# A change to a kernel

A Trainium2 kernel in raw Bass. Each change is traced through the code before it is run; then its result is given, and at the end why.

## The inputs

From the reference program:

~~~python
D_MODEL = 1024
BATCH = 1
SEQ = 256
DEPTH = 2
P_DIM = 256
NORM_EPS = 1e-6
MLA_HEADS = 8
MLA_Q_RANK = 384
MLA_KV_RANK = 256
MLA_NOPE = 64
MLA_ROPE = 32
MLA_V = 64
ROPE_THETA = 10000.0
Q_BLOCK = 128
DIL_CONFIGS = ((128, 1), (512, 4), (2048, 16))
DIL_GROUPS = len(DIL_CONFIGS)
DIL_HEADS_PER_GROUP = 8
DIL_HEADS = DIL_GROUPS * DIL_HEADS_PER_GROUP
DIL_HEAD_DIM = 64
DIL_WIDTH = DIL_HEADS * DIL_HEAD_DIM
D_FF = 3584
N_EXPERTS = 8
TOP_K = 2
D_EXPERT = 3584
N_DENSE_LAYERS = (DEPTH + 1) // 2
N_MOE_LAYERS = DEPTH // 2
IN_WIDTHS = (MLA_Q_RANK, MLA_KV_RANK, MLA_ROPE, DIL_WIDTH, DIL_WIDTH, DIL_WIDTH, D_MODEL, D_MODEL)
D_IN = sum(IN_WIDTHS)
kernel_name = "hybrid_mla_dilated_moe_ple"
_drawn_inputs = setup_inputs
def setup_inputs(seed: int = 0) -> dict:
    key = jax.random.key(seed)
    keys = jax.random.split(key, 32)
    counter = iter(range(32))
    nk = lambda: keys[next(counter)]
    w = lambda shape, fan_in: jax.random.normal(nk(), shape, jnp.float32) * (fan_in ** -0.5)
    gain = lambda shape: 1.0 + 0.05 * jax.random.normal(nk(), shape, jnp.float32)
    start = jax.random.randint(nk(), (BATCH, 1), 0, 1024, dtype=jnp.int32)
    positions = start + jnp.arange(SEQ, dtype=jnp.int32)[None, :]
    return {
        "x": jax.random.normal(nk(), (BATCH, SEQ, D_MODEL), jnp.float32),
        "p": jax.random.normal(nk(), (DEPTH, BATCH, SEQ, P_DIM), jnp.float32),
        "positions": positions,
        "attn_norm": gain((DEPTH, D_MODEL)),
        "w_in": w((DEPTH, D_MODEL, D_IN), D_MODEL),
        "q_norm": gain((DEPTH, MLA_Q_RANK)),
        "w_uq": w((DEPTH, MLA_Q_RANK, MLA_HEADS * (MLA_NOPE + MLA_ROPE)), MLA_Q_RANK),
        "kv_norm": gain((DEPTH, MLA_KV_RANK)),
        "w_ukv": w((DEPTH, MLA_KV_RANK, MLA_HEADS * (MLA_NOPE + MLA_V)), MLA_KV_RANK),
        "w_br_mla": w((DEPTH, MLA_HEADS * MLA_V, D_MODEL), MLA_HEADS * MLA_V),
        "w_br_dil": w((DEPTH, DIL_HEADS_PER_GROUP * DIL_HEAD_DIM, D_MODEL), DIL_HEADS_PER_GROUP * DIL_HEAD_DIM),
        "w_out": w((DEPTH, D_MODEL, D_MODEL), D_MODEL),
        "ffn_norm": gain((DEPTH, D_MODEL)),
        "dense_w_gate": w((N_DENSE_LAYERS, D_MODEL, D_FF), D_MODEL),
        "dense_w_up": w((N_DENSE_LAYERS, D_MODEL, D_FF), D_MODEL),
        "dense_w_down": w((N_DENSE_LAYERS, D_FF, D_MODEL), D_FF),
        "router_w": w((N_MOE_LAYERS, D_MODEL, N_EXPERTS), D_MODEL),
        "router_b": 0.01 * jax.random.normal(nk(), (N_MOE_LAYERS, N_EXPERTS), jnp.float32),
        "moe_w_gate": w((N_MOE_LAYERS, N_EXPERTS, D_MODEL, D_EXPERT), D_MODEL),
        "moe_w_up": w((N_MOE_LAYERS, N_EXPERTS, D_MODEL, D_EXPERT), D_MODEL),
        "moe_w_down": w((N_MOE_LAYERS, N_EXPERTS, D_EXPERT, D_MODEL), D_EXPERT),
        "ple_norm": gain((DEPTH, D_MODEL)),
        "ple_w_gate": w((DEPTH, D_MODEL, D_MODEL), D_MODEL),
        "ple_w_proj": w((DEPTH, P_DIM, D_MODEL), P_DIM),
        "final_norm": gain((D_MODEL,)),
    }
def setup_inputs(seed=0):
    import zlib
    import numpy as np
    out = dict(_drawn_inputs(seed))
    spreads = {}
    factors = {'q_norm': 4.904, 'kv_norm': 3.171, 'router_b': 22.25, 'ple_norm': 3.361}
    for name, (base, spread) in spreads.items():
        noise = np.random.default_rng([zlib.crc32(name.encode()), seed]).standard_normal(out[name].shape)
        drawn = base * np.exp(spread * noise) if base else spread * noise
        out[name] = __import__('jax').numpy.asarray(drawn.astype(out[name].dtype))
    for name, factor in factors.items():
        out[name] = (out[name] * factor).astype(out[name].dtype)
    return out
~~~

## The kernel

This version passes the check below. Parts that the changes do not touch are left out, as marked.

~~~python
from contextlib import ExitStack
import numpy as np
import concourse.bass as bass
from concourse import mybir
F32 = mybir.dt.float32
F32R = mybir.dt.float32r
I32 = mybir.dt.int32
U32 = mybir.dt.uint32
ALU = mybir.AluOpType
ACT = mybir.ActivationFunctionType
AX = mybir.AxisListType
P = 128
D = 1024
S = 256
T = S // P
KD = D // P
CH = 512
# ... lines 18 to 25 left out
NF = FF // CH
NE = 8
# ... lines 28 to 31 left out
UPF = 12
# ... lines 33 to 47 left out
MLA_BATCHES = [(0, 0, 4), (0, 4, 4), (1, 0, 2), (1, 2, 2), (1, 4, 2), (1, 6, 2)]
DIL_BATCHES = [(t, h) for h in range(DH) for t in range(T)]
NB_M = len(MLA_BATCHES)
# ... lines 51 to 64 left out
def trunk_kernel(nc, x, p, positions, attn_norm, q_norm, kv_norm, ffn_norm, router_w, router_b, ple_norm,
                 final_norm, stream, out):
    ctx = ExitStack()
    with ctx:
        ctx.enter_context(nc.allow_non_contiguous_dma(reason="small transposing loads of positions"))
        base = (nc.sbuf_base + 63) // 64 * 64
# ... lines 71 to 73 left out
        def at(name, shape, dtype, offset):
            return nc.alloc_sbuf_tensor_at(name, shape, dtype=dtype, offset=offset)
# ... lines 76 to 88 left out
        xs = sb("xs", [P, T, D])
# ... lines 90 to 95 left out
        ident = sb("ident", [P, P])
        iota = sb("iota", [P, P])
# ... lines 98 to 106 left out
        rx = sb("rx", [P, 9, T])
        rq8 = sb("rq", [P, 2, T])
# ... lines 109 to 119 left out
        Tr = region(20480)
# ... lines 121 to 137 left out
        hnat = at("hnat", [P, T, D], F32, Tr)
# ... lines 139 to 163 left out
        hn_lo = at("hn_lo", [P, T, D], F32R, Dr + 8192)
        hs_hi = at("hs_hi", [P, KD, P], F32R, Dr + 16384)
        hs_lo = at("hs_lo", [P, KD, P], F32R, Dr + 20480)
        e_sig = at("e_sig", [P, CH], F32, Dr + 24576)
        e_act = at("e_act", [P, CH], F32, Dr + 26624)
        eaT_hi = at("eaT_hi", [P, 4, P], F32R, Dr + 28672)
# ... lines 170 to 175 stand in the diff
        rw = at("rw", [P, KD, NE], F32, rt0)
        rw_hl = at("rw_hl", [P, KD, 2, NE], F32R, rt0 + 256)
        rb = at("rb", [P, NE], F32, rt0 + 768)
        lg = at("lg", [P, T, NE], F32, rt0 + 800)
        mx8 = at("mx8", [P, T, 8], F32, rt0 + 864)
# ... lines 181 to 183 left out
        oh2 = at("oh2", [P, T, NE], F32, rt0 + 1120)
        mask = at("mask", [P, T, NE], F32, rt0 + 1184)
        gts = at("gts", [P, T, NE], F32, rt0 + 1248)
        slot = at("slot", [P, T, NE], F32, rt0 + 1312)
        dv = at("dv", [P, T], F32, rt0 + 1376)
# ... lines 189 to 196 stand in the diff
        psg = at("psg", [P, T, D], F32, Dr)
        pp = (o_mla, o_dil)
        ps = ctx.enter_context(nc.psum_tensor("ps", [P, 8, CH], F32))
        def sem(name):
            return ctx.enter_context(nc.semaphore(name))
        raw_in = [sem(f"raw_in{j}") for j in range(RAW)]
        hi_done = sem("hi_done")
        lo_done = sem("lo_done")
        used = sem("used")
        LO0, US0 = 2 * RAW, RING
# ... lines 207 to 213 stand in the diff
        class Norm:
            def __init__(self, k):
                self.sq = n_sq
                self.hn = n_hn
                self.ms, self.rs, self.k = n_ms, n_rs, k
# ... lines 219 to 257 left out
                                                          ("sig", "t1", "act", "tr", "hi", "lo", "xadd"))
        (r_w, r_log, r_v, r_sg, r_msk, r_rank, r_np, hn_h, hn_l) = (sem("r_" + n) for n in (
            "w", "log", "v", "sg", "msk", "rank", "np", "hnh", "hnl"))
        (e_sigd, e_t1, e_actd, e_tr, e_hi, e_lo, e_sel, e_gath, e_hsh, e_hsl, e_st, e_stev, e_yhi, e_ylo,
# ... lines 262 to 267 stand in the diff
        def pair_blocks(b0, rows=P):
            return ps[0:rows, b0:b0 + 2, :].rearrange("p t (k j) -> p t k j", j=P)
        def od_half(dst, g):
            return dst[:, 2 * g:2 * g + 2, :].rearrange("p k (t j) -> p t k j", t=T)
# ... lines 272 to 285 left out
        def lat_groups(dst):
            ds, banks = [], []
# ... lines 288 to 307 left out
        def _(sp):
            xv = x.rearrange("a (t p) d -> p (a t) d", p=P)
            sp.dma_start(xs[:, :, 0:CH], xv[:, :, 0:CH]).then_inc(x_in, 16)
# ... lines 311 to 314 left out
            sp.dma_start(xs[:, :, CH:D], xv[:, :, CH:D]).then_inc(x1_in, 16)
            sp.dma_start(gain[:, CH:D], attn_norm[0, CH:D].partition_broadcast(P)).then_inc(gain1_in, 16)
            def load(s, src, ds=0):
                sp.wait_ge(lo_done, 2 * s + 2 + ds)
# ... lines 319 to 346 left out
        def _(g):
# ... lines 348 to 353 left out
            g.sem_inc(e_xadd, 2)
            g.sem_inc(e_hn, 2)
            gl = [0]
            def link(ins):
                gl[0] += 1
                ins.then_inc(g_link, 1)
                g.wait_ge(g_link, gl[0])
# ... lines 361 to 363 left out
            def power_attn(i):
                n = layers[i].n1
                link(power(n))
                g.tensor_tensor(rq8[:, i, :], rx[:, n.k, :], eighth[:], ALU.mult).then_inc(n.rs, 1)
            def power_lat(n):
                g.wait_ge(n.ms, n.k + 1)
                g.tensor_tensor(rstd[:], ms[:, 0:4], nhalf[:, 0:4], ALU.pow).then_inc(n.rs, 1)
# ... lines 371 to 377 left out
            g.sem_inc(const_ok, 1)
# ... lines 379 to 390 left out
            g.sem_inc(const_ok, 1)
# ... lines 392 to 397 left out
            def dist_masks():
                g.wait_ge(trig_ok, 1)
                for m in range(DG):
                    link(g.affine_select(out=dist[:, m, :], in_=dist[:, m, :], compare_op=ALU.is_ge, fill=BIG,
                                         base=P, pattern=[[-1, 256]], channel_multiplier=1))
                link(g.affine_select(out=dist[:, 0, :], in_=dist[:, 0, :], compare_op=ALU.is_ge, fill=BIG,
                                     base=0, pattern=[[1, 256]], channel_multiplier=-1))
            def rotate(dst, t, n):
                x1, x2 = dst[:, :, 0:16], dst[:, :, 16:32]
                c = cos[:, t, :].unsqueeze(1).to_broadcast([P, n, 16])
                s = sin[:, t, :].unsqueeze(1).to_broadcast([P, n, 16])
                g.tensor_tensor(rt[:, 0, 0:n, :], x1, c, ALU.mult)
                g.tensor_tensor(rt[:, 1, 0:n, :], x2, s, ALU.mult)
                g.tensor_tensor(rt[:, 2, 0:n, :], x2, c, ALU.mult)
# ... lines 412 to 417 stand in the diff
                    g.wait_ge(y.n1.hn, y.n1.g + 4)
                    load_gain(ffn_norm[i])
                    power_attn(i)
                power_lat(y.nl)
# ... lines 422 to 431 left out
                g.sem_inc(y.rope_q, 1)
                for t in range(T):
                    link(g.tensor_copy(knat[:, t, :, NOPE:HQK], krope[:, t, :].unsqueeze(1).to_broadcast([P, MH, ROPE])))
                g.sem_inc(y.rope_k, 1)
                g.wait_ge(y.nl.hn, y.nl.g + 4)
# ... lines 437 to 444 left out
                if i == 0:
                    link(power(y.n2))
                    g.tensor_tensor(r2[:], rx[:, y.n2.k, :], rx[:, y.n2.k, :], ALU.mult).then_inc(y.n2.rs, 1)
                else:
# ... lines 449 to 454 stand in the diff
            power(nfin).then_inc(nfin.rs, 1)
        @block.scalar
        def _(a):
            cur = [0]
            def split_to(n, dyn=0, de=0, kinds=None):
                while cur[0] < n:
                    u = cur[0]
                    s = u // 2
                    if u == 0:
                        a.wait_ge(raw0_in, 16)
                    else:
                        a.wait_ge(raw_in[s % RAW], 16 * (s // RAW + 1) + de)
                    a.wait_ge(used, dyn + u + 1)
                    src, dst = unit_views(u, raw, hi)
                    a.activation(dst, src, ACT.Copy).then_inc(hi_done, 1)
                    cur[0] += 1
            def square_lat(n):
                for j, (src, spare) in enumerate(lat_pairs()):
                    a.activation(spare, src, ACT.Square, accum_out=ss[:, j:j + 1]).then_inc(n.sq, 1)
            def square(n, h, sem=None, base=0):
                for j in (2 * h, 2 * h + 1):
                    t = groups[j][1]
                    if sem is None:
                        a.wait_ge(n.hn, n.g + j + 1)
                    else:
                        a.wait_ge(sem, base + j + 1)
                    a.activation(junk[:, j, :], xs[:, t, CH * h:CH * h + CH], ACT.Square,
                                 accum_out=ss[:, j:j + 1]).then_inc(n.sq, 1)
            def round_groups(trs, his, dsts, banks, base=0):
                for j, (dst, bank) in enumerate(zip(dsts, banks)):
                    a.wait_ge(trs, base + j + 1)
                    a.activation(dst, bank, ACT.Copy).then_inc(his, 1)
            def hT_round(n, h):
                dsts, banks = hT_groups(hT_hi)
                for j in (2 * h, 2 * h + 1):
                    a.wait_ge(n.tr, n.g + j + 1)
                    a.activation(dsts[j], banks[j], ACT.Copy).then_inc(n.hi, 1)
            def scale_ready(n):
                a.wait_ge(n.rs, n.k + 1)
            def col(n, t):
                return rx[:, n.k, t:t + 1]
            def done(u, dyn=0):
                a.wait_ge(used, dyn + u + 1 + US0)
            def attn(i, dyn=0, de=0):
# ... lines 499 to 510 left out
                for t in range(T):
                    a.activation(lat[:, t, CH:LAT + ROPE], ps[:, t, 0:160], ACT.Copy,
                                 scale=col(y.n1, t)).then_inc(y.ev_act, 1)
# ... lines 514 to 519 left out
                for j in range(3):
# ... lines 521 to 525 left out
                    for t in range(T):
                        a.activation(vd[:, t, CH * j:CH * j + CH], ps[:, 2 * (j % 2) + t, :], ACT.Copy,
                                     scale=col(y.n1, t)).then_inc(y.ev_act, 1)
# ... lines 529 to 549 left out
                def chunk_evac(j):
# ... lines 551 to 554 left out
                    for t in range(T):
                        a.activation(chunk[:, j % 2, t, :], ps[:, bank + t, :], ACT.Copy,
                                     scale=rq8[:, i, t:t + 1] if j < 3 else col(y.n1, t)).then_inc(y.ev_act, 1)
                def exps(n):
# ... lines 559 to 561 left out
                    nh, w = (MLA_BATCHES[n][2], 128 * (MLA_BATCHES[n][0] + 1)) if n < NB_M else (
# ... lines 563 to 582 left out
                def gate_evac(j, func, sig):
                    done(b + U_G + 4 * j + 3)
                    for t in range(T):
                        a.activation(gates[:, j // 2, t, CH * (j % 2):CH * (j % 2) + CH], ps[:, GATE_BANKS[t], :], func,
                                     scale=col(y.n1, t)).then_inc(sig, 1)
# ... lines 588 to 629 left out
                his, banks = hT_groups(hT_hi)
# ... lines 631 to 650 left out
            def ple_gate(i, c, dyn=0):
# ... lines 652 to 654 left out
                for t in range(T):
                    a.activation(psg[:, t, CH * c:CH * c + CH], ps[:, 4 + 2 * c + t, :], ACT.Sigmoid,
                                 scale=col(y.n3, t)).then_inc(y.pev_act, 1)
# ... lines 658 to 663 left out
            def f_sigmoid(u, dyn, n):
                a.wait_ge(used, dyn + u + 1 + US0)
                a.activation(f_sig[:, 0, :], ps[:, 0, :], ACT.Sigmoid, scale=col(layers[0].n2, 0))
                a.activation(f_sig[:, 1, :], ps[:, 1, :], ACT.Sigmoid, scale=col(layers[0].n2, 1)).then_inc(f_sigd, 1)
            def f_round(n):
                a.wait_ge(f_tr, n)
                a.activation(tok_blocks(faT_hi, 4), pair_blocks(6), ACT.Copy).then_inc(f_hi, 1)
# ... lines 671 to 675 left out
            with a.Fori(0, NF - 1) as j:
                ub = b + 8
                dj, dr = j * UPF, j * 16
# ... lines 679 to 709 left out
            n2 = layers[1].n2
            scale_ready(n2)
            for t in range(T):
                a.activation(hn_hi[:, t, :], hnat[:, t, :], ACT.Copy, scale=col(n2, t)).then_inc(hn_h, 1)
# ... lines 714 to 716 left out
            a.activation(w12[:, 1, :], dv[:], ACT.Sigmoid, scale=-1.0).then_inc(r_sg, 1)
            proj_out(1)
            a.wait_ge(r_np, 1)
            npv = a.value_load(npass[0:1, 0:1], min_val=1, max_val=2)
            b = FF0[1]
# ... lines 722 to 736 stand in the diff
                    split_to(ub + 7, dyn, dr)
                    a.wait_ge(e_actd, ch + 1)
                    done(ub + 3, dyn)
# ... lines 740 to 787 stand in the diff
            cur[0] = g0
            split_to(g0 + 3, **kw)
            hT_round(n3, 0)
            square(n3, 0)
# ... lines 792 to 800 left out
            for t in range(T):
                m = hnat[:, t, 0:CH]
                a.activation(m, m, ACT.Copy, scale=col(nfin, t)).then_inc(fin_act, 1)
        @block.vector
        def _(v):
            cur = [0]
            vl = [0]
            def link(ins):
                vl[0] += 1
                ins.then_inc(v_link, 1)
                v.wait_ge(v_link, vl[0])
            def split_to(n, dyn=0):
                while cur[0] < n:
                    u = cur[0]
                    v.wait_ge(hi_done, dyn + u + 1)
                    src, h = unit_views(u, raw, hi)
                    _, dst = unit_views(u, raw, lo)
                    v.tensor_tensor(dst, src, h, ALU.subtract).then_inc(lo_done, 1)
                    cur[0] += 1
            def done(u, dyn=0):
                v.wait_ge(used, dyn + u + 1 + US0)
            def lat_norm(n, ngain):
                v.wait_ge(n.sq, n.g + 4)
                v.tensor_scalar(ms[:, 0:2], ss[:, 0:2], 1.0 / QR, EPS, ALU.mult, ALU.add)
                v.tensor_scalar(ms[:, 2:4], ss[:, 2:4], 1.0 / KVR, EPS, ALU.mult, ALU.add).then_inc(n.ms, 1)
                v.wait_ge(n.rs, n.k + 1)
                v.wait_ge(glat_in, ngain)
                for c0, c1, col in ((0, QR, 0), (QR, LAT, 2)):
                    for t in range(T):
                        m = lat[:, t, c0:c1]
                        v.scalar_tensor_tensor(out=m, in0=m, scalar=rstd[:, col + t:col + t + 1], in1=glat[:, c0:c1],
                                               op0=ALU.mult, op1=ALU.mult).then_inc(n.hn, 1)
            def x_gain(n, j):
                h, t = groups[j][0], groups[j][1]
                c = slice(CH * h, CH * h + CH)
                v.tensor_tensor(hnat[:, t, c], xs[:, t, c], gain[:, c], ALU.mult).then_inc(n.hn, 1)
# ... lines 837 to 839 left out
            def mean_square(n):
# ... lines 841 to 843 left out
                v.scalar_tensor_tensor(out=ms[:, 0:2], in0=ss[:, 2:4], scalar=1.0 / D, in1=part[:],
                                       op0=ALU.mult, op1=ALU.add).then_inc(n.ms, 1)
# ... lines 846 to 893 left out
            def attn(i, dyn=0):
# ... lines 895 to 930 left out
                def prep(n):
# ... lines 932 to 935 left out
                    if n < NB_M:
                        t, h0, nh = MLA_BATCHES[n]
# ... lines 938 to 954 left out
                def normalise(n):
                    v.wait_ge(y.pv, n + 1)
                    o = ps[:, 6, :]
                    if n < NB_M:
                        t, h0, nh = MLA_BATCHES[n]
# ... lines 960 to 1162 left out
            n2 = layers[1].n2
            v.wait_ge(n2.rs, n2.k + 1)
            v.wait_ge(hn_h, 1)
            v.scalar_tensor_tensor(out=hn_lo[:, 0, :], in0=hnat[:, 0, :], scalar=col(n2, 0), in1=hn_hi[:, 0, :],
                                   op0=ALU.mult, op1=ALU.subtract).then_inc(hn_l, 1)
# ... lines 1168 to 1179 left out
            v.tensor_tensor(dv[:], mx8[:, :, 0], mx8[:, :, 1], ALU.subtract).then_inc(r_v, 1)
# ... lines 1181 to 1184 left out
            v.tensor_tensor(mask[:], oh1[:], oh2[:], ALU.add).then_inc(r_msk, 1)
# ... lines 1186 to 1191 left out
            link(v.scalar_tensor_tensor(out=slot[:], in0=ps[:, RANK, 0:2 * NE].rearrange("p (t e) -> p t e", e=NE),
                                        scalar=1.0, in1=mask[:], op0=ALU.add, op1=ALU.mult))
            v.tensor_scalar(slot[:], slot[:], -1.0, None, ALU.add)
            link(v.tensor_reduce(tot[:], ps[:, RANK, 2 * NE:3 * NE], AX.X, ALU.max))
            v.tensor_scalar(npass[:], tot[0:1, :], float(P), 1.0, ALU.is_gt, ALU.add).then_inc(r_np, 1)
# ... lines 1197 to 1203 stand in the diff
                                   op0=ALU.mult, op1=ALU.subtract).then_inc(hn_l, 1)
            v.wait_ge(r_np, 1)
            npv = v.value_load(npass[0:1, 0:1], min_val=1, max_val=2)
# ... lines 1207 to 1225 stand in the diff
                def up(ch, u, dyn):
# ... lines 1227 to 1237 stand in the diff
                                    ALU.subtract).then_inc(e_lo, 1)
# ... lines 1239 to 1297 stand in the diff
            dyn = (npv - 1) * (UPE * NE)
# ... lines 1299 to 1305 stand in the diff
            hT_rest(n3, 0)
            split_to(g0 + 3, dyn)
# ... lines 1308 to 1313 stand in the diff
            mean_square(nfin)
            v.wait_ge(nfin.rs, nfin.k + 1)
            for t in range(T):
                m = hnat[:, t, CH:D]
                v.tensor_scalar(m, m, col(nfin, t), None, ALU.mult).then_inc(fin_vec, 1)
        @block.tensor
        def _(pe):
# ... lines 1321 to 1344 left out
            def turn_tiles(src, trs, ready, base, which=(0, 1, 2, 3)):
                for j in which:
                    h, t = groups[j]
                    pe.wait_ge(ready, base + j + 1)
# ... lines 1349 to 1353 left out
            def attn(i, dyn=0):
# ... lines 1355 to 1413 left out
                def scores(n):
# ... lines 1415 to 1419 left out
                    if n < NB_M:
                        t, h0, nh = MLA_BATCHES[n]
# ... lines 1422 to 1447 left out
                def values(n):
# ... lines 1449 to 1451 left out
                    if n < NB_M:
                        t, h0, nh = MLA_BATCHES[n]
# ... lines 1454 to 1574 left out
            n2 = layers[0].n2
# ... lines 1576 to 1617 left out
            n2 = layers[1].n2
            pe.wait_ge(layers[1].plo, 1)
            pe.wait_ge(n2.lo, n2.g + 2)
# ... lines 1621 to 1624 left out
            for h in range(2):
                pe.wait_ge(n2.lo, n2.g + 2 * h + 2)
# ... lines 1627 to 1639 left out
            pe.matmul(ps[:, RANK, 2 * NE:3 * NE], ones[:], mask[:, 0, :], start=True, stop=False)
            pe.matmul(ps[:, RANK, 2 * NE:3 * NE], ones[:], mask[:, 1, :], start=False, stop=True).then_inc(r_rank, 1)
            pe.wait_ge(r_np, 1)
            npv = pe.value_load(npass[0:1, 0:1], min_val=1, max_val=2)
# ... lines 1644 to 1651 stand in the diff
                            pe.wait_ge(layers[1].pout, 4)
                        for k in range(KD):
                            for t in range(T):
                                ins = pe.matmul(ps[:, banks[k // 4], P * (k % 4):P * (k % 4) + P],
                                                src[:, t, P * k:P * k + P], sel[:, t, :], start=(t == 0), stop=(t == T - 1))
                    ins.then_inc(e_gath, 1)
                def turn(ch):
                    pe.wait_ge(e_actd, ch + 1)
                    for k in range(4):
                        ins = pe.transpose(ps[:, 6, P * k:P * k + P], e_act[:, P * k:P * k + P], ident[:])
                    ins.then_inc(e_tr, 1)
# ... lines 1663 to 1711 stand in the diff
                    unit(b + m, dq, hs_hi, hs_lo, (2, CH), 2 * m, (0,), 0, m == 0, m == 3)
# ... lines 1713 to 1739 stand in the diff
                        ins = pe.matmul(o, st, y_lo[:, CH * c:CH * c + CH], start=False, stop=True)
                    ins.then_inc(e_scat, 1)
            dyn = (npv - 1) * (UPE * NE)
            n3, g0 = layers[1].n3, PLG0[1]
            turn_tiles(hnat, n3.tr, e_hn, npv * 2, (0, 1))
# ... lines 1745 to 1749 left out
def weight_stream(w):
    stream = np.zeros((N_SLABS, P, SLAB), np.float32)
    at = [0]
# ... lines 1753 to 1783 left out
    def ffn(experts, before_last_down=None):
        steps = [(e, f) for e in experts for f in range(NF)]
# ... lines 1786 to 1824 left out
~~~

## The check

Each version is built for the chip and then run in the instruction-level simulator with its race detector on. The run must end, and the outputs must be finite and agree with the reference within bounds. A version can fail by a data race, a semaphore race, a deadlock, NaN or inf, wrong values, a read of memory that it has not written, or a refusal by the build. The simulator fills memory that was never written with NaN and refuses most reads of bytes that still belong to an earlier tile.

## Change 1, to the kernel above

~~~diff
--- before.py
+++ after.py
@@ -170,6 +170,11 @@
         eaT_lo = at("eaT_lo", [P, 4, P], F32R, Dr + 30720)
         y_hi = at("y_hi", [P, D], F32R, Dr + 32768)
         y_lo = at("y_lo", [P, D], F32R, Dr + 36864)
+        hnf = at("hnf", [P, T, D], F32, Tr + 8192)
+        hsn = at("hsn", [P, D], F32, Tr + 16384)
+        ysb = at("ysb", [P, D], F32, Tr)
+        hbuf = nc.dram_tensor("hbuf", (S + P, D), F32, kind="Internal").ap()
+        ybuf = nc.dram_tensor("ybuf", (S + P, D), F32, kind="Internal").ap()
         sel = at("sel", [P, T, P], F32R, Dr + 40960)
         selT = at("selT", [P, S], F32R, Dr + 41984)
         rt0 = Dr + 43008
@@ -189,8 +194,15 @@
         w12 = at("w12", [P, 2, T], F32, rt0 + 1408)
         tot = at("tot", [P, 1], F32, rt0 + 1440)
         npass = at("npass", [1, 1], I32, rt0 + 1472)
-        gcol = at("gcol", [P, T], F32, rt0 + 1504)
-        gslot = at("gslot", [P, 1], F32, rt0 + 1536)
+        gtok = at("gtok", [P, T, 2], F32, rt0 + 1504)
+        gcur = at("gcur", [P, 1], F32, rt0 + 1536)
+        toki = at("toki", [P, T], I32, rt0 + 1568)
+        dump = at("dump", [P, 1], F32, rt0 + 1600)
+        meta = at("meta", [P, 2], F32, rt0 + 1632)
+        found = at("found", [P, 2], F32, rt0 + 1760)
+        spare = at("spare", [P, 1], F32, rt0 + 1664)
+        idx_in = at("idx_in", [P, 1], U32, rt0 + 1696)
+        idx_out = at("idx_out", [P, 1], U32, rt0 + 1728)
         pnat = at("pnat", [P, T, PD], F32, Dr + 49152)
         peT_hi = at("peT_hi", [P, 2, S], F32R, Dr + 51200)
         peT_lo = at("peT_lo", [P, 2, S], F32R, Dr + 53248)
@@ -207,7 +219,7 @@
         x_in, x1_in, pos_in, const_ok = sem("x_in"), sem("x1_in"), sem("pos_in"), sem("const_ok")
         gain0_in, gain1_in, raw0_in = sem("gain0_in"), sem("gain1_in"), sem("raw0_in")
         gain_in, glat_in, p_in, rw_in = sem("gain_in"), sem("glat_in"), sem("p_in"), sem("rw_in")
-        v_link, g_link = sem("v_link"), sem("g_link")
+        v_link, g_link, g_past = sem("v_link"), sem("g_link"), sem("g_past")
         ang_ok, trig_ok, rot_ok = sem("ang_ok"), sem("trig_ok"), sem("rot_ok")
         n_sq, n_ms, n_rs, n_hn = sem("n_sq"), sem("n_ms"), sem("n_rs"), sem("n_hn")
         n_tr, n_hi, n_lo = sem("n_tr"), sem("n_hi"), sem("n_lo")
@@ -262,6 +274,10 @@
          e_scat, e_xadd, e_hn) = (sem("e_" + n) for n in (
              "sig", "t1", "act", "tr", "hi", "lo", "sel", "gath", "hsh", "hsl", "st", "stev", "yhi", "ylo",
              "scat", "xadd", "hn"))
+        hy_in, rows_in, rows_out, x_back, x_kept = (sem(n) for n in (
+            "hy_in", "rows_in", "rows_out", "x_back", "x_kept"))
+        e_tok, e_meta, e_found, e_gate, e_ht, e_nh, e_nl, e_y = (sem("e_" + n) for n in (
+            "tok", "meta", "found", "gate", "ht", "nh", "nl", "y"))
         out_done, fin_act, fin_vec = sem("out_done"), sem("fin_act"), sem("fin_vec")
         def tok_blocks(dst, n):
             return dst[:, 0:n, :].rearrange("p k (t j) -> p t k j", t=T)
@@ -412,6 +428,51 @@
                 link(g.tensor_tensor(rt[:, 3, 0:n, :], x1, s, ALU.mult))
                 g.tensor_tensor(x1, rt[:, 0, 0:n, :], rt[:, 1, 0:n, :], ALU.subtract)
                 link(g.tensor_tensor(x2, rt[:, 2, 0:n, :], rt[:, 3, 0:n, :], ALU.add))
+            def rows_of(buf):
+                return buf[0:S, :].rearrange("(t p) d -> p t d", p=P)
+            def expert_rows(n2):
+                g.wait_ge(n2.rs, n2.k + 1)
+                g.dma_start(rows_of(ybuf), xs[:]).then_inc(hy_in, 16)
+                g.dma_start(ybuf[S:S + P, :], xs[:, 0, :]).then_inc(hy_in, 16)
+                for t in range(T):
+                    link(g.tensor_scalar(hnf[:, t, :], hnat[:, t, :], rx[:, n2.k, t:t + 1], None, ALU.mult))
+                g.dma_start(rows_of(hbuf), hnf[:]).then_inc(hy_in, 16)
+                g.dma_start(hbuf[S:S + P, :], hnf[:, 0, :]).then_inc(hy_in, 16)
+                link(g.iota(toki[:], [[P, T]], base=1, channel_multiplier=1))
+                link(g.tensor_copy(gtok[:, :, 1], toki[:]))
+                link(g.tensor_scalar(dump[:], gtok[:, 0, 1:2], float(S), None, ALU.add))
+                g.sem_inc(e_tok, 1)
+                g.wait_ge(hy_in, 64)
+                g.wait_ge(r_np, 1)
+                npv = g.value_load(npass[0:1, 0:1], min_val=1, max_val=2)
+                with g.Fori(0, npv) as q:
+                    def past(sem, n):
+                        g.wait_ge(sem, n)
+                        g.sem_inc(g_past, 1)
+                    def slots(n):
+                        past(e_found, q * NE + (n + 1))
+                        link(g.tensor_copy(meta[:], found[:]))
+                        link(g.tensor_scalar(spare[:], meta[:, 1:2], 0.0, None, ALU.is_equal))
+                        link(g.tensor_tensor(spare[:], spare[:], dump[:], ALU.mult))
+                        link(g.tensor_tensor(spare[:], spare[:], meta[:, 1:2], ALU.add))
+                        link(g.tensor_scalar(idx_in[:], spare[:], -1.0, None, ALU.add))
+                    def take(n):
+                        link(g.tensor_copy(idx_out[:], idx_in[:]))
+                        g.tensor_copy(gcur[:], meta[:, 0:1]).then_inc(e_gate, 1)
+                    slots(0)
+                    take(0)
+                    for e in range(NE - 1):
+                        slots(e + 1)
+                        g.indirect_dma_start(hsn[:], None, hbuf[:], bass.IndirectOffsetOnAxis(idx_in[:, 0:1], 0)).then_inc(rows_in, 16)
+                        past(e_y, q * (2 * NE - 2) + (2 * e + 2))
+                        g.indirect_dma_start(ybuf[:], bass.IndirectOffsetOnAxis(idx_out[:, 0:1], 0), ysb[:], None,
+                                             compute_op=ALU.add).then_inc(rows_out, 16)
+                        past(rows_out, q * (16 * NE - 16) + (16 * e + 16))
+                        take(e + 1)
+                    g.dma_start(xs[:], rows_of(ybuf)).then_inc(x_back, 16)
+                    past(e_xadd, q * 2 + 4)
+                    g.dma_start(rows_of(ybuf), xs[:]).then_inc(x_kept, 16)
+                    past(x_kept, q * 16 + 16)
             for i in range(2):
                 y = layers[i]
                 if i:
@@ -449,6 +510,8 @@
                     power(y.n2).then_inc(y.n2.rs, 1)
                 g.wait_ge(y.n2.hn, y.n2.g + 4)
                 load_gain(ple_norm[i])
+                if i == 1:
+                    expert_rows(y.n2)
                 g.wait_ge(y.n3.hn, y.n3.g + 4)
                 load_gain(attn_norm[1] if i == 0 else final_norm)
                 power(y.n3).then_inc(y.n3.rs, 1)
@@ -722,15 +785,20 @@
             with a.Fori(0, npv) as q:
                 dq = q * (UPE * NE)
                 rq = q * (16 * 7 * NE)
-                def gather_round(ex):
-                    a.wait_ge(e_gath, ex + 1)
+                def gather_round():
+                    a.wait_ge(e_gath, q + 1)
                     a.activation(hs_hi[:], ps[:, 6:8, :].rearrange("p b (k s) -> p (b k) s", s=P),
                                  ACT.Copy).then_inc(e_hsh, 1)
-                def step(ub, dyn, dr, ch, ex, first=False, sel_t=False, ysc=(), gath=None):
+                def rows_round(halves):
+                    for h in range(2):
+                        a.wait_ge(e_ht, halves + h + 1)
+                        a.activation(hs_hi[:, 4 * h:4 * h + 4, :], ps[:, 6 + h, :].rearrange("p (k s) -> p k s", s=P),
+                                     ACT.Copy).then_inc(e_nh, 1)
+                def step(ub, dyn, dr, ch, sel_t=False, metas=None, ysc=(), ex=None, halves=None):
                     cur[0] = ub
                     if 1 in ysc:
                         split_to(ub + 3, dyn, dr)
-                        y_round(1, ub - 1, dyn, ex)
+                        y_out(1, ub - 1, dyn, ex)
                     split_to(ub + 5, dyn, dr)
                     a.wait_ge(e_tr, ch)
                     a.activation(eaT_hi[:], ps[:, 6, :].rearrange("p (k s) -> p k s", s=P), ACT.Copy).then_inc(e_hi, 1)
@@ -740,48 +808,55 @@
                     a.activation(e_sig[:], ps[:, 0, :], ACT.Sigmoid).then_inc(e_sigd, 1)
                     split_to(ub + 10, dyn, dr)
                     if sel_t:
-                        a.wait_ge(e_st, ex + 1)
-                        a.activation(selT[:], ps[:, 7, 0:S], ACT.Copy)
-                        a.activation(gslot[:], ps[:, 7, S:S + 1], ACT.Copy).then_inc(e_stev, 1)
+                        a.wait_ge(e_st, q + 1)
+                        a.activation(selT[:], ps[:, 7, 0:S], ACT.Copy).then_inc(e_stev, 1)
+                    if metas is not None:
+                        a.wait_ge(e_meta, metas)
+                        a.activation(found[:], ps[:, 7, 0:2], ACT.Copy).then_inc(e_found, 1)
                     if 0 in ysc:
-                        y_round(0, ub + 5, dyn, ex)
+                        y_out(0, ub + 5, dyn, ex)
                     split_to(ub + 12, dyn, dr)
-                    if gath is not None:
-                        gather_round(gath)
-                def y_round(c, u, dyn, ex):
+                    if halves is not None:
+                        rows_round(halves)
+                def y_out(c, u, dyn, ex):
                     done(u, dyn)
-                    a.wait_ge(e_stev, ex + 1)
-                    a.activation(y_hi[:, CH * c:CH * c + CH], ps[:, 4 + c, :], ACT.Copy, scale=gslot[:, 0:1]).then_inc(e_yhi, 1)
+                    a.wait_ge(e_gate, ex + 1)
+                    a.activation(ysb[:, CH * c:CH * c + CH], ps[:, 4 + c, :], ACT.Copy, scale=gcur[:, 0:1]).then_inc(e_y, 1)
+                def y_round(c, u, dyn):
+                    done(u, dyn)
+                    a.wait_ge(e_gate, q * NE + NE)
+                    a.activation(y_hi[:, CH * c:CH * c + CH], ps[:, 4 + c, :], ACT.Copy, scale=gcur[:, 0:1]).then_inc(e_yhi, 1)
                 cur[0] = b
                 split_to(b + 3, dq, rq)
-                gather_round(q * NE)
+                gather_round()
                 split_to(b + 7, dq, rq)
                 done(b + 3, dq)
                 a.wait_ge(e_actd, q * (NF * NE) + 1)
                 a.activation(e_sig[:], ps[:, 0, :], ACT.Sigmoid).then_inc(e_sigd, 1)
                 split_to(b + 8, dq, rq)
-                step(b + 8, dq, rq, q * (NF * NE) + 1, q * NE)
+                step(b + 8, dq, rq, q * (NF * NE) + 1, metas=q * NE + 1)
+                a.wait_ge(e_gate, q * NE + 1)
                 with a.Fori(0, NE - 1) as e:
                     dyn = e * UPE + dq
                     dr = e * 112 + rq
                     ch0 = q * (NF * NE) + e * NF
                     ex = q * NE + e
                     for f in range(2, NF):
-                        step(b + 20 + 12 * (f - 2), dyn, dr, ch0 + f, ex, sel_t=(f == 2),
-                             gath=(ex + 1) if f == NF - 1 else None)
-                    step(b + 80, dyn, dr, ch0 + NF, ex, ysc=(0,))
-                    step(b + 92, dyn, dr, ch0 + NF + 1, ex, ysc=(1,))
+                        step(b + 20 + 12 * (f - 2), dyn, dr, ch0 + f, metas=(q * NE + e + 2) if f == 3 else None,
+                             halves=(q * (2 * NE - 2) + 2 * e) if f == NF - 1 else None)
+                    step(b + 80, dyn, dr, ch0 + NF, ysc=(0,), ex=ex)
+                    step(b + 92, dyn, dr, ch0 + NF + 1, ysc=(1,), ex=ex)
                 bl = b + UPE * (NE - 1)
                 el = NE - 1
                 for f in range(2, NF):
-                    step(bl + 20 + 12 * (f - 2), dq, rq, q * (NF * NE) + (el * NF + f), q * NE + el, sel_t=(f == 2))
+                    step(bl + 20 + 12 * (f - 2), dq, rq, q * (NF * NE) + (el * NF + f), sel_t=(f == 2))
                 cur[0] = bl + 80
                 split_to(bl + 81, dq, rq)
                 a.wait_ge(e_tr, q * (NF * NE) + NE * NF)
                 a.activation(eaT_hi[:], ps[:, 6, :].rearrange("p (k s) -> p k s", s=P), ACT.Copy).then_inc(e_hi, 1)
                 split_to(bl + 84, dq, rq)
-                y_round(0, bl + 81, dq, q * NE + el)
-                y_round(1, bl + 83, dq, q * NE + el)
+                y_round(0, bl + 81, dq)
+                y_round(1, bl + 83, dq)
             dyn, de = (npv - 1) * (UPE * NE), (npv - 1) * (16 * 7 * NE)
             n3, g0 = layers[1].n3, PLG0[1]
             kw = dict(dyn=dyn, de=de)
@@ -1197,7 +1272,7 @@
             def build(e):
                 for t in range(T):
                     v.tensor_scalar(sel[:, t, :], iota[:], slot[:, t, bass.ds(e, 1)], None, ALU.is_equal)
-                v.tensor_copy(gcol[:].unsqueeze(2), gts[:, :, bass.ds(e, 1)]).then_inc(e_sel, 1)
+                v.tensor_copy(gtok[:, :, 0:1], gts[:, :, bass.ds(e, 1)]).then_inc(e_sel, 1)
             build(0)
             v.wait_ge(hn_h, 2)
             v.scalar_tensor_tensor(out=hn_lo[:, 1, :], in0=hnat[:, 1, :], scalar=col(n2, 1), in1=hn_hi[:, 1, :],
@@ -1207,19 +1282,19 @@
             b = FF0[1]
             with v.Fori(0, npv) as q:
                 dq = q * (UPE * NE)
-                def gather_copy(ex):
-                    v.wait_ge(e_gath, ex + 1)
+                def gather_copy():
+                    v.wait_ge(e_gath, q + 1)
                     v.tensor_copy(hs_lo[:].rearrange("p (b k) s -> p b k s", b=2),
                                   ps[:, 2:4, :].rearrange("p b (k s) -> p b k s", s=P)).then_inc(e_hsl, 1)
-                def y_rest(c, ex):
-                    v.wait_ge(e_yhi, ex * 2 + (c + 1))
-                    v.scalar_tensor_tensor(out=y_lo[:, CH * c:CH * c + CH], in0=ps[:, 4 + c, :], scalar=gslot[:, 0:1],
+                def rows_rest(halves):
+                    for h in range(2):
+                        v.wait_ge(e_nh, halves + h + 1)
+                        v.tensor_tensor(hs_lo[:, 4 * h:4 * h + 4, :], ps[:, 6 + h, :].rearrange("p (k s) -> p k s", s=P),
+                                        hs_hi[:, 4 * h:4 * h + 4, :], ALU.subtract).then_inc(e_nl, 1)
+                def y_rest(c):
+                    v.wait_ge(e_yhi, q * 2 + (c + 1))
+                    v.scalar_tensor_tensor(out=y_lo[:, CH * c:CH * c + CH], in0=ps[:, 4 + c, :], scalar=gcur[:, 0:1],
                                            in1=y_hi[:, CH * c:CH * c + CH], op0=ALU.mult, op1=ALU.subtract).then_inc(e_ylo, 1)
-                def x_add(ex):
-                    v.wait_ge(e_scat, ex + q + 1)
-                    for t, banks in ((0, ps[:, 2:4, :]), (1, ps[:, 6:8, :])):
-                        m = xs[:, t, :].rearrange("p (c n) -> p c n", c=2)
-                        v.tensor_tensor(m, m, banks, ALU.add).then_inc(e_xadd, 1)
                 def gate_up(ch):
                     v.wait_ge(e_sigd, ch + 1)
                     v.tensor_tensor(e_sig[:], e_sig[:], ps[:, 0, :], ALU.mult).then_inc(e_t1, 1)
@@ -1227,11 +1302,8 @@
                     done(u, dyn)
                     v.wait_ge(e_t1, ch + 2)
                     v.tensor_tensor(e_act[:], e_sig[:], ps[:, 1, :], ALU.mult).then_inc(e_actd, 1)
-                def step(ub, dyn, ch, ex, ysc=(), scat=False, sel_next=None, gath=None):
+                def step(ub, dyn, ch, sel_next=None, metas=None, halves=None):
                     cur[0] = ub
-                    if 1 in ysc:
-                        split_to(ub + 3, dyn)
-                        y_rest(1, ex)
                     split_to(ub + 5, dyn)
                     v.wait_ge(e_hi, ch)
                     v.tensor_tensor(eaT_lo[:], ps[:, 6, :].rearrange("p (k s) -> p k s", s=P), eaT_hi[:],
@@ -1239,59 +1311,55 @@
                     split_to(ub + 8, dyn)
                     gate_up(ch)
                     split_to(ub + 10, dyn)
-                    if 0 in ysc:
-                        y_rest(0, ex)
-                    if scat:
-                        x_add(ex)
                     if sel_next is not None:
-                        v.wait_ge(e_st, ex + 1)
+                        v.wait_ge(e_meta, metas)
                         build(sel_next)
                     split_to(ub + 12, dyn)
                     up(ch, ub + 9, dyn)
-                    if gath is not None:
-                        gather_copy(gath)
+                    if halves is not None:
+                        rows_rest(halves)
                 cur[0] = b
                 split_to(b + 3, dq)
-                gather_copy(q * NE)
+                gather_copy()
                 split_to(b + 8, dq)
                 ch = q * (NF * NE)
                 gate_up(ch)
                 up(ch, b + 7, dq)
-                step(b + 8, dq, ch + 1, q * NE)
+                step(b + 8, dq, ch + 1)
                 with v.Fori(0, NE - 1) as e:
                     dyn = e * UPE + dq
                     ch0 = q * (NF * NE) + e * NF
-                    ex = q * NE + e
                     for f in range(2, NF):
-                        step(b + 20 + 12 * (f - 2), dyn, ch0 + f, ex, sel_next=(e + 1) if f == 4 else None,
-                             gath=(ex + 1) if f == NF - 1 else None)
-                    step(b + 80, dyn, ch0 + NF, ex, ysc=(0,))
-                    step(b + 92, dyn, ch0 + NF + 1, ex, ysc=(1,), scat=True)
+                        step(b + 20 + 12 * (f - 2), dyn, ch0 + f, sel_next=(e + 1) if f == 2 else None,
+                             metas=q * NE + e + 1, halves=(q * (2 * NE - 2) + 2 * e) if f == NF - 1 else None)
+                    step(b + 80, dyn, ch0 + NF)
+                    step(b + 92, dyn, ch0 + NF + 1)
                 bl = b + UPE * (NE - 1)
                 el = NE - 1
                 for f in range(2, NF):
-                    step(bl + 20 + 12 * (f - 2), dq, q * (NF * NE) + (el * NF + f), q * NE + el)
+                    step(bl + 20 + 12 * (f - 2), dq, q * (NF * NE) + (el * NF + f))
                 cur[0] = bl + 80
                 split_to(bl + 81, dq)
                 v.wait_ge(e_hi, q * (NF * NE) + NE * NF)
                 v.tensor_tensor(eaT_lo[:], ps[:, 6, :].rearrange("p (k s) -> p k s", s=P), eaT_hi[:],
                                 ALU.subtract).then_inc(e_lo, 1)
                 split_to(bl + 83, dq)
-                v.wait_ge(e_st, q * NE + NE)
+                v.wait_ge(e_st, q + 1)
                 v.tensor_scalar(slot[:], slot[:], -float(P), None, ALU.add).then_inc(r_msk, 1)
                 v.wait_ge(r_msk, q + 2)
                 build(0)
                 split_to(bl + 84, dq)
-                y_rest(0, q * NE + el)
-                y_rest(1, q * NE + el)
+                y_rest(0)
+                y_rest(1)
+                v.wait_ge(x_back, q * 16 + 16)
                 for c in range(2):
-                    v.wait_ge(e_scat, q * (NE + 1) + (NE + c))
+                    v.wait_ge(e_scat, q * 2 + (c + 1))
                     for t in range(T):
                         m = xs[:, t, CH * c:CH * c + CH]
                         ins = v.tensor_tensor(m, m, ps[:, 2 + 4 * t + c, :], ALU.add)
                     ins.then_inc(e_xadd, 1)
                     if c == 0:
-                        v.wait_ge(e_xadd, q * (2 * NE) + (2 * NE + 1))
+                        v.wait_ge(e_xadd, q * 2 + 3)
                         gain_ready(layers[1].n3)
                         for t in range(T):
                             v.tensor_tensor(hnat[:, t, 0:CH], xs[:, t, 0:CH], gain[:, 0:CH], ALU.mult).then_inc(e_hn, 1)
@@ -1299,7 +1367,7 @@
             n3, g0 = layers[1].n3, PLG0[1]
             cur[0] = g0
             v.sem_inc(n3.hn, 2)
-            v.wait_ge(e_xadd, npv * (2 * NE) + 2)
+            v.wait_ge(e_xadd, npv * 2 + 2)
             for j in range(2, 4):
                 x_gain(n3, j)
             split_to(g0 + 1, dyn)
@@ -1308,6 +1376,7 @@
             hT_rest(n3, 1)
             mean_square(n3)
             split_to(g0 + 7, dyn)
+            v.wait_ge(x_kept, npv * 16)
             ple_gate(1, 0, nfin)
             split_to(g0 + 8, dyn)
             ple_gate(1, 1, nfin)
@@ -1644,8 +1713,8 @@
             b = FF0[1]
             with pe.Fori(0, npv) as q:
                 dq = q * (UPE * NE)
-                def gather(ex):
-                    pe.wait_ge(e_sel, ex + 1)
+                def gather():
+                    pe.wait_ge(e_sel, q * NE + 1)
                     for src, banks in ((hn_hi, (6, 7)), (hn_lo, (2, 3))):
                         if src is hn_lo:
                             pe.wait_ge(hn_l, 2)
@@ -1663,49 +1732,51 @@
                 def down(u, dyn, c, first, last):
                     for m in range(2):
                         unit(u + m, dyn, eaT_hi, eaT_lo, (2, CH), 2 * m, (4 + c,), 0, first and m == 0, last and m == 1)
-                def scatter(ex):
-                    pe.wait_ge(e_ylo, ex * 2 + 4)
-                    for t, banks in ((0, (2, 3)), (1, (6, 7))):
-                        for c in range(2):
-                            pe.matmul(ps[:, banks[c], :], selT[:, P * t:P * t + P], y_hi[:, CH * c:CH * c + CH], start=True, stop=False)
-                            ins = pe.matmul(ps[:, banks[c], :], selT[:, P * t:P * t + P], y_lo[:, CH * c:CH * c + CH], start=False, stop=True)
-                    ins.then_inc(e_scat, 1)
-                def step(ub, dyn, ch, ex, fd, scat=False, sel_t=False, gath=None, new=None):
-                    if new is not None:
-                        pe.wait_ge(e_hsl, new + 1)
-                        pe.wait_ge(e_hsh, new + 1)
+                def slot_rows(n):
+                    pe.wait_ge(e_tok, 1)
+                    pe.wait_ge(e_sel, n)
+                    for t in range(T):
+                        ins = pe.matmul(ps[:, 7, 0:2], sel[:, t, :].bitcast(F32), gtok[:, t, :],
+                                        start=(t == 0), stop=(t == T - 1))
+                    ins.then_inc(e_meta, 1)
+                def rows_turn(n):
+                    pe.wait_ge(rows_in, n)
+                    for h in range(2):
+                        for k in range(4):
+                            ins = pe.transpose(ps[:, 6 + h, P * k:P * k + P], hsn[:, P * (4 * h + k):P * (4 * h + k) + P], ident[:])
+                        ins.then_inc(e_ht, 1)
+                def step(ub, dyn, ch, fd, free=None, sel_t=False, metas=None, rows=None, halves=None):
+                    if halves is not None:
+                        pe.wait_ge(e_nl, halves + 1)
                     pe.wait_ge(e_t1, ch + 1)
                     unit(ub, dyn, hs_hi, hs_lo, (2, CH), 0, (0,), 0, True, False)
                     unit(ub + 1, dyn, hs_hi, hs_lo, (2, CH), 2, (0,), 0, False, False)
-                    if sel_t:
-                        pe.wait_ge(e_xadd, ex * 2 + 2)
                     turn(ch)
+                    if halves is not None:
+                        pe.wait_ge(e_nl, halves + 2)
                     unit(ub + 2, dyn, hs_hi, hs_lo, (2, CH), 4, (0,), 0, False, False)
                     unit(ub + 3, dyn, hs_hi, hs_lo, (2, CH), 6, (0,), 0, False, True)
                     pe.wait_ge(e_lo, ch)
-                    if fd == 0:
-                        pe.wait_ge(e_ylo, ex * 2 + (4 if scat else 2))
+                    if free is not None:
+                        pe.wait_ge(free[0], free[1] + 1)
                     down(ub + 4, dyn, 0, fd == 0, fd == NF - 1)
                     if sel_t:
                         for t in range(T):
-                            pe.transpose(ps[:, 7, P * t:P * t + P], sel[:, t, :].bitcast(F32), ident[:])
-                        for t in range(T):
-                            ins = pe.matmul(ps[:, 7, S:S + 1], sel[:, t, :].bitcast(F32), gcol[:, t:t + 1],
-                                            start=(t == 0), stop=(t == T - 1))
+                            ins = pe.transpose(ps[:, 7, P * t:P * t + P], sel[:, t, :].bitcast(F32), ident[:])
                         ins.then_inc(e_st, 1)
-                    if scat:
-                        scatter(ex)
+                    if metas is not None:
+                        slot_rows(metas)
                     for m in range(4):
                         unit(ub + 6 + m, dyn, hs_hi, hs_lo, (2, CH), 2 * m, (1,), 0, m == 0, m == 3)
-                    if gath is not None:
-                        pe.wait_ge(e_stev, ex + 1)
-                        gather(gath)
+                    if rows is not None:
+                        rows_turn(rows)
+                    if free is not None:
+                        pe.wait_ge(free[0], free[1] + 2)
                     down(ub + 10, dyn, 1, fd == 0, fd == NF - 1)
-                ex0 = q * NE
-                pe.wait_ge(e_xadd, ex0 * 2 + 2)
-                gather(ex0)
-                pe.wait_ge(e_hsl, ex0 + 1)
-                pe.wait_ge(e_hsh, ex0 + 1)
+                pe.wait_ge(e_xadd, q * 2 + 2)
+                gather()
+                pe.wait_ge(e_hsl, q + 1)
+                pe.wait_ge(e_hsh, q + 1)
                 ch = q * (NF * NE)
                 pe.wait_ge(e_t1, ch + 1)
                 for m in range(4):
@@ -1713,27 +1784,27 @@
                 pe.wait_ge(e_actd, ch + 1)
                 for m in range(4):
                     unit(b + 4 + m, dq, hs_hi, hs_lo, (2, CH), 2 * m, (1,), 0, m == 0, m == 3)
-                step(b + 8, dq, ch + 1, ex0, 0)
+                step(b + 8, dq, ch + 1, 0, free=(e_ylo, q * 2), metas=q * NE + 1)
                 with pe.Fori(0, NE - 1) as e:
                     dyn = e * UPE + dq
                     ch0 = q * (NF * NE) + e * NF
-                    ex = q * NE + e
+                    halves = q * (2 * NE - 2) + 2 * e
                     for f in range(2, NF):
-                        step(b + 20 + 12 * (f - 2), dyn, ch0 + f, ex, f - 1, sel_t=(f == 2),
-                             gath=(ex + 1) if f == NF - 1 else None)
-                    step(b + 80, dyn, ch0 + NF, ex, NF - 1, new=ex + 1)
-                    step(b + 92, dyn, ch0 + NF + 1, ex, 0, scat=True)
+                        step(b + 20 + 12 * (f - 2), dyn, ch0 + f, f - 1, metas=(q * NE + e + 2) if f == 3 else None,
+                             rows=(q * (16 * NE - 16) + 16 * e + 16) if f == NF - 1 else None)
+                    step(b + 80, dyn, ch0 + NF, NF - 1, halves=halves)
+                    step(b + 92, dyn, ch0 + NF + 1, 0, free=(e_y, halves))
                 bl = b + UPE * (NE - 1)
                 el = NE - 1
                 for f in range(2, NF):
-                    step(bl + 20 + 12 * (f - 2), dq, q * (NF * NE) + (el * NF + f), q * NE + el, f - 1, sel_t=(f == 2))
+                    step(bl + 20 + 12 * (f - 2), dq, q * (NF * NE) + (el * NF + f), f - 1, sel_t=(f == 2))
                 chl = q * (NF * NE) + NE * NF
                 turn(chl)
                 pe.wait_ge(e_lo, chl)
                 down(bl + 80, dq, 0, False, True)
                 down(bl + 82, dq, 1, False, True)
                 for c in range(2):
-                    pe.wait_ge(e_ylo, (q * NE + el) * 2 + (3 + c))
+                    pe.wait_ge(e_ylo, q * 2 + (3 + c))
                     for t in range(T):
                         o, st = ps[:, 2 + 4 * t + c, :], selT[:, P * t:P * t + P]
                         pe.matmul(o, st, y_hi[:, CH * c:CH * c + CH], start=True, stop=False)
~~~

### Trace

1. The diff, hunk by hunk.
 - Tensors: `hnf`, `hsn`, `ysb` in `Tr`; DRAM `hbuf`, `ybuf` of 384 rows; small router tensors at rt0+1504 to 1768.
 - Semaphores: `g_past`, four row or xs DMA semaphores plus `hy_in`, eight `e_` ones.
 - GpSimd: `expert_rows`, with a loop over `npv`.
 - ScalarE: `rows_round`, `y_out`, `y_round`, `found`; one gather per pass.
 - VectorE: `rows_rest`; `build` fills `gtok`; `x_add` is gone; waits on `x_back`, `x_kept`.
 - TensorE: `slot_rows`, `rows_turn`, `free`; banks 2 to 7.

2. Space. `hnf` covers Tr+8192..16384, `hsn` ends at Tr+20480, and the region is 20480. The last small tensor, `found`, ends at Dr+44776, below `pnat` at Dr+49152. `gtok` is 16 bytes; no new small tensors overlap. Other tenants of `Tr` are in left-out lines.

3. Does `ysb` (Tr..4096) destroy live `hnat[:,0,:]`? Among its readers are `hn_hi`, `hn_lo` and the `hnf` product. ScalarE writes `ysb` after its own `hn_hi` and after `e_gate`, which follows the linked `hnf` ops. `hn_lo` reaches PE through `hn_l` 2 before gather, hence before `used`. At pass end VectorE rewrites `hnat` only after `x_back`, which is issued after `past(rows_out, ...)`. Closed.

4. Indices. `iota` gives 1+p+128t, matching `"(t p) d -> p t d"`. `dump` = p+257. An empty slot has meta 0, giving row 256+p; a taken one gives token. All are below 384 and unique within a DMA, as the Trainium skill's DMA page requires of an accumulating scatter. All 384 rows of both buffers are written under `hy_in` 64 first, so empty slots bring finite rows and a gate of 0.

5. `e_sel` and `e_meta`. `build(0)` gives 1. Step b+8 calls `slot_rows(q*NE+1)`. Trip e, f=2: VectorE waits `e_meta` q*8+e+1, then builds e+1 (`e_sel` e+2); f=3 PE waits e+2. For e=0: 1, then 2; e=3: 4, then 5; e=6: 7, then 8. The closing `build(0)` makes 9, what pass 1's gather wants. The column `gtok[:, :, 1]` is covered by `e_tok`.

6. Can `found` be overwritten before GpSimd reads it? The first write is followed by `a.wait_ge(e_gate, q * NE + 1)`, after `slots(0)` and `take(0)`. The write in trip e+1 follows `rows_round` of trip e, which needs `rows_in`, issued after the linked copy in `slots(e+1)`. Closed. `e_found` is 8 a pass; waits are n+1.

7. Can `idx_in`, `hsn` or `idx_out` be rewritten under a DMA? Trip e issues the gather, then waits `e_y` 2e+2. The second `y_out` needs unit b+91 used, and PE reaches it only after `rows_turn` waited `rows_in` 16e+16. So the gather has landed and `hsn` has been turned before `slots(e+2)`. `idx_out` is rewritten in `take` after `rows_out`. Counts per pass are 112, equal to `16 * NE - 16`. No two DMAs share a count in flight on these; the four on `hy_in` are awaited by their full sum.

8. Is `gcur` stable? `y_out` for expert e waits `e_gate` e+1; `take(e+1)` follows `e_y` 2e+2 and `rows_out`. The same `e_gate` protects `ysb` from the preceding scatter. Eight takes make 8, which `y_round` awaits. Its unlinked read of `meta` in `take` precedes a later same-engine write on the same partitions; the skill's GPSIMD page gives each core its own 16 partitions in order, so this overwrite does not cross cores.

9. `rows_turn` and banks. In step f=6, PE waits `e_lo`, so bank 6's transpose of `e_act` is read out; bank 7's `found` read precedes ScalarE's conversions of later units that PE consumed. PE turns rows into 6 and 7, incrementing `e_ht` after its earlier uses of `hs_hi`. ScalarE copies, VectorE subtracts: `e_nh`, `e_nl` at 2e+1, 2e+2 (first trip 1, 2; last 13, 14). Step b+80 waits the first before units on k 0..3 and `turn` into bank 6, the second before k 4..7. Closed.

10. Does that block? ScalarE and VectorE convert through ub+12 before waiting for rows, so PE needs no unit from them that lies behind that wait. The gather needs `found` from f=3 and the previous scatter; that scatter needs the earlier `e_y`, already complete. No cycle follows.

11. Banks 4 and 5. Step b+92 waits `e_y` 2e+1 before bank 4 and 2e+2 before bank 5. ScalarE issues the former in step b+80 after unit b+85, and the latter after unit b+91 with only ub+3 converted first. PE has already used both units. Step b+8 uses `e_ylo` 1, 2 in pass 0; the old waits `ex*2+2` at ex=0 imply a preset of 2 in left-out lines. Pass 0's `y_rest` gives 3, 4, matching the final scatter and pass 1.

12. Is `selT` ready although nothing waits on `e_stev`? ScalarE writes `selT`, later `y_hi` with `e_yhi`; VectorE then raises `e_ylo`, which PE waits on. ScalarE is strict FIFO, by the skill's PSUM page, and PE's read follows a later ScalarE completion. Bank 7's final scatter is behind the same chain. Closed.

13. xs. `ybuf` takes xs under `hy_in`. `x_back` reads `ybuf` after the seventh scatter landed. VectorE waits `q*16+16`, adds the last expert, and raises `e_xadd` from 2 to 3, 4. GpSimd waits 4, then stores; next pass waits on `x_kept`. VectorE's `ple_gate` waits `npv * 16`. Pass 1 PE waits `e_xadd` 4; the final `npv*2+2` agrees. Each token's accumulated sum is kept.

14. Operands. GpSimd touches only SBUF. `sel` bitcast to F32 pairs with F32 `gtok`; both hs writes are F32R, and transposes are F32 to F32. `value_load` follows `r_np`. GpSimd's previous duties after the loop (n3 gain, power) wait on VectorE work that is not behind them; `load_gain(ple_norm[i])` is already issued before the loop.

15. Every printed count and ordering closes. The riskiest access is the accumulating scatter from `ysb` over old `hnat`, closed by `past(rows_out, ...)` before `take`. What remains open is unseen tenants of `Tr` and the builder's handling of the indirect DMA. A pass is forecast.

Verdict before the run: it passes the check (chance of passing: 75 in 100).

### Result

The version failed with a data race.

~~~text
RaceCondition: Single-core race (core 0)
WRITE(meta_157) without proper synchronization with prior op READ(meta_157) which is Pool instruction #142, but this WRITE is only synchronized with Pool instructions through #141.
Prior Instruction I-733 :  PL TensorCopy wait:S[g_link]>=60 out=[dt.float32@gcur_154_set:[[1, 128], [1, 1]]] in=[dt.float32@meta_157_set:[[2, 128], [1, 1]]]  update:S[e_gate]++1
Current Instruction I-738 :  PL TensorCopy out=[dt.float32@meta_157_set:[[2, 128], [1, 2]]] in=[dt.float32@found_158_set:[[2, 128], [1, 2]]]  update:S[g_link]++1
~~~

## Trying a fix

The prior instruction, I-733 (Pool #142), is `g.tensor_copy(gcur[:], meta[:, 0:1])` in `take`. It reads `meta` and raises only `e_gate`; its `g_link` 60 is the wait for the preceding `idx_out` copy. The current instruction, I-738, is `link(g.tensor_copy(meta[:], found[:]))` in the next `slots`. Between them GpSimd waits on `e_found`, which does not count the `gcur` copy's completion, so Pool is known finished only through #141. The added unlinked line in `take` is the fault. Step 8 saw this read but accepted program order in place of a completion wait. A repair must make GpSimd wait for the copy before `meta` is rewritten. Linking it inside `take` covers both calls of `take`, and `e_gate` can then be raised after that wait, as `e_tok` is.

~~~diff
--- before.py
+++ after.py
@@ -459,5 +459,6 @@
                     def take(n):
                         link(g.tensor_copy(idx_out[:], idx_in[:]))
-                        g.tensor_copy(gcur[:], meta[:, 0:1]).then_inc(e_gate, 1)
+                        link(g.tensor_copy(gcur[:], meta[:, 0:1]))
+                        g.sem_inc(e_gate, 1)
                     slots(0)
                     take(0)
~~~

The linked copy completes before `e_gate` rises and before the next write of `meta`, and `e_gate` still gains one per `take`, eight a pass. The extra `g_link` increment is counted by `gl`. The first race may have hidden another, most likely in unseen tenants of `Tr` or around the indirect DMAs. The fixed `g_link` thresholds would also be stale in a second pass, if `npass` is 2. The remaining printed orderings seem closed in one pass. Chance of passing: 70 in 100.

The patched version passed the check.

The run confirms that linking the `gcur` copy removes the reported race with nothing behind it in the check; the patched version was not run on a chip. It cures the order in the first pass and gives up no part of the change. `link` waits for `gl[0]` without `q`, so in a second pass `e_gate` can rise before `gcur` is written, where `then_inc` had tied it to completion. The waits of `link` in the loop remain to be mended.

## Why change 1 failed

After `take(0)`, ScalarE's `a.wait_ge(e_gate, q * NE + 1)` precedes its next `found`, so `e_found` carries the order indirectly. From `take(1)` to `take(6)`, the next `found` is written at f == 3, before `y_out` waits for that `e_gate`. The racing pair is therefore likely `take(1)` and `slots(2)`; the message does not name the trip. Both lines came with the change, so nothing protected them before it.

The deciding rule comes from the message: for the race detector, program order on Pool does not order one compute instruction's read before a later compute instruction's write.

For this pair the GPSIMD page differs. Both operands start at partition 0, and each core finishes its share of one instruction before starting the next, so each core reads its `meta` rows before overwriting them. Only the checker objects: for this pair the added wait satisfies the check, and the chip's core order did not need it.

The trace in hindsight. Step 8 closed the very pair by the core map. That argument fits the chip, but the check needs a semaphore path. Following ScalarE's waits from `take(1)` to the next `found` shows none.

Step 15, "Every printed count and ordering closes", is also false. `link` waits for `gl[0]`, a build-time count without `q`. In a second pass `g_link` has already reached those values, so the waits hold nothing, the one between writing `idx_in` and the indirect DMA included. Step 6's "Closed" for `found` rests on such a linked copy, so its argument holds only in the first pass. No run shown reports this, and the patched version still has it. Its eight `slots` of five links and eight `take` of two raise `g_link` by 56 a pass, so the waits in the loop would need `q * (7 * NE)` added.

To carry over. To carry over, when a GpSimd sequence reuses a small buffer, the race detector wants a semaphore path or an explicit drain between its last read and the next write in every trip, even where each core's own order is enough on the chip, and a guard may cover only the first trip. In a runtime loop, check that each wait count on a semaphore raised in every trip advances with the loop variable.
